# A change to a kernel

A Trainium2 kernel in Tile. Each change is traced through the code before it is run; then its result is given, and at the end why.

## The inputs

From the reference program:

~~~python
D_MODEL = 1024
BATCH = 1
SEQ = 1024
DEPTH = 1
H_R = 8
N_R = 64
C_R = H_R * N_R
DECAY_LORA = 64
AAA_LORA = 64
GATE_LORA = 128
RW_SIZES = (C_R, C_R, C_R, DECAY_LORA, AAA_LORA, GATE_LORA)
RW_COLS = sum(RW_SIZES)
LNX_EPS = 64e-5
H_M = 4
DK_M = 64
DV_M = 128
C_MQK = H_M * DK_M
C_MV = H_M * DV_M
ML_SIZES = (C_MQK, C_MQK, C_MV, C_MV, H_M, H_M)
ML_COLS = sum(ML_SIZES)
QK_CONV = 4
CHUNK = 64
GATE_CAP = 15.0
N_IN = RW_COLS + ML_COLS
D_MIX = C_R + C_MV
D_FF = 2816
FFN_CONV = 3
NORM_EPS = 1e-6
_first_inputs = first_inputs
_narrow_inputs = first_inputs
DEPTH_2 = 2
HEAD_DIM = 64
A_HEADS = 4
B_HEADS = 6
C_Q_HEADS = 6
C_KV_HEADS = 2
C_GROUP = C_Q_HEADS // C_KV_HEADS
A_W = A_HEADS * HEAD_DIM
B_W = B_HEADS * HEAD_DIM
C_W = C_Q_HEADS * HEAD_DIM
C_KV_W = C_KV_HEADS * HEAD_DIM
Q_BLOCK = 128
BAND_BLOCK = 128
SWA_WINDOW = 128
DILATED_PATTERNS = ((128, 1), (512, 4), (2048, 16))
ROPE_THETA = 10000.0
RMS_EPS = 1e-6
IN_COLS = sum(SPLIT_SIZES)
def setup_inputs(seed=0):
    out = dict(first_inputs(seed))
    for name, value in second_inputs(seed + 1).items():
        if name != "x":
            out[name + "_2"] = value
    return out
def setup_inputs(seed=0):
    import zlib
    import numpy as np
    out = dict(_drawn_inputs(seed))
    spreads = {}
    factors = {'norm_g_2': 6.837, 'b_forget_2': 4.22, 'sinks_2': 8.0}
    for name, (base, spread) in spreads.items():
        noise = np.random.default_rng([zlib.crc32(name.encode()), seed]).standard_normal(out[name].shape)
        drawn = base * np.exp(spread * noise) if base else spread * noise
        out[name] = __import__('jax').numpy.asarray(drawn.astype(out[name].dtype))
    for name, factor in factors.items():
        out[name] = (out[name] * factor).astype(out[name].dtype)
    return out
~~~

## The kernel

This version passes the check below. Parts that the changes do not touch are left out, as marked.

~~~python
import math
from contextlib import ExitStack, contextmanager
import numpy as np
import concourse.bacc as bacc
import concourse.bass as bass
import concourse.tile as tile
from concourse import mybir
from concourse.bass_utils import run_bass_kernel_spmd
F32 = mybir.dt.float32
F32R = mybir.dt.float32r
F16 = mybir.dt.float16
BF16 = mybir.dt.bfloat16
I32 = mybir.dt.int32
AF = mybir.ActivationFunctionType
ALU = mybir.AluOpType
AX = mybir.AxisListType
PSUM = bass.MemoryType.PSUM
DRAM = bass.MemoryType.DRAM
T = 1024
D = 1024
NF = 22
NEG = -1.0e30
# ... lines 23 to 26 left out
NG = 6
PA = 56, 1, 48, 1
BF, BL = 0, 100
_PC = {}
_n = 0
for _name, _w in (("norm1", 8), ("norm2", 8), ("normf", 8), ("n2", 16), ("final", 8),
                  ("mu", 14), ("w0", 4), ("a0", 4), ("k_k", 4), ("k_a", 4), ("r_k", 4),
                  ("lnx_w", 4), ("lnx_b", 4), ("cw", 16), ("cb", 4), ("mh", 4),
                  ("fw", 66), ("fb", 22), ("gb", 1), ("bf", 2), ("sink", 12)):
    _PC[_name] = (_n, _w)
    _n += _w
NP = _n
_CC = {}
_n = 0
for _name, _w in (("ident", 128), ("triq", 128), ("trik", 128), ("am", 128),
                  ("lvl", 6 * 64), ("lvlx", 64), ("idc", 64), ("bones", 128), ("hsel", 2),
                  ("sel4", 512), ("stripb", 1024), ("stripc", 256), ("cos", 1024), ("sin", 1024)):
    _CC[_name] = (_n, _w)
    _n += _w
NC = _n
def constants():
    c = np.zeros((128, NC), np.float32)
    def put(name, a):
        o, w = _CC[name]
        c[:a.shape[0], o:o + w] = a
# ... lines 52 to 61 left out
        same = (s // (2 * n)) == (g // (2 * n))
# ... lines 63 to 90 left out
def merge(*streams):
    at = [((i + 0.5) / len(s), j, x) for j, s in enumerate(streams) for i, x in enumerate(s)]
    return [x for _, _, x in sorted(at, key=lambda a: a[:2])]
def free(stream):
    return [None] * len(stream)
def spread(stream, n):
    return [x for s in stream for x in [None] * n + [s]]
class Parts:
    def __init__(self, tile):
        self.of, self.n = tile, 0
    def tile(self, shape, dt, **kw):
        self.n += shape[1]
        return self.of[:, self.n - shape[1]:self.n]
class Kern:
    def __init__(self, tc, ap, stop=None, dbg=None):
        self.tc, self.nc, self.ap = tc, tc.nc, ap
        self.n = 0
        self.stop, self.dbg = stop, dbg or {}
        self.gm, self.paces, self.grp, self.brk, self.todo = [], [], None, True, []
    def t(self, pool, shape, tag, dt=F32, **kw):
        self.n += 1
        return pool.tile(shape, dt, tag=tag, name=f"{tag}_{self.n}", **kw)
    @contextmanager
    def pools(self, side=None, **kw):
        with ExitStack() as st:
            out = []
            for name, bufs in kw.items():
                self.n += 1
                if name.startswith("ps"):
                    out.append(st.enter_context(self.tc.tile_pool(name=f"{name}{self.n}", bufs=bufs, space=PSUM, side=side)))
                else:
                    out.append(st.enter_context(self.tc.tile_pool(name=f"{name}{self.n}", bufs=bufs, side=side)))
            yield out if len(out) > 1 else out[0]
    def par(self, name, j=0, n=1):
        o, _ = _PC[name]
        return self.pk[:, o + j:o + j + n]
    def cload(self, pool, name, parts=128):
        o, w = _CC[name]
        t = self.t(pool, [parts, w], "c_" + name)
        self.nc.sync.dma_start(t, self.ap["cst"][:parts, o:o + w])
        return t
    def act(self, out, in_, func=AF.Copy, bias=None, scale=1.0, **kw):
        self.brk = True
        if bias is None:
            return self.nc.scalar.activation(out, in_, func, scale=scale, **kw)
        else:
            return self.nc.scalar.activation(out, in_, func, bias=bias, scale=scale, **kw)
    def tt(self, out, a, b, op=ALU.mult, eng=None):
        self.brk = True
        (eng or self.nc.vector).tensor_tensor(out, a, b, op=op)
    def ts(self, out, a, s1, s2=None, op0=ALU.mult, op1=ALU.add, eng=None):
        self.brk = True
        if s2 is None:
            (eng or self.nc.vector).tensor_scalar(out, a, s1, None, op0=op0)
        else:
            (eng or self.nc.vector).tensor_scalar(out, a, s1, s2, op0=op0, op1=op1)
    def stt(self, out, a, s, b, op0=ALU.mult, op1=ALU.add, **kw):
        self.brk = True
        return self.nc.vector.scalar_tensor_tensor(out, a, s, b, op0=op0, op1=op1, **kw)
    def mm(self, out, lhsT, rhs, start=True, stop=True, **kw):
        return self.pe(self.nc.tensor.matmul(out, lhsT, rhs, start=start, stop=stop, **kw))
    def tr(self, out, in_, ident):
        return self.pe(self.nc.tensor.transpose(out, in_, ident))
    def rsqrt(self, pool, v, tag):
        sh = list(v.shape)
        y = self.t(pool, sh, tag + "y")
        q = self.t(pool, sh, tag + "q")
        self.ts(y.bitcast(I32), v.bitcast(I32), 1, op0=ALU.logical_shift_right)
        self.ts(y.bitcast(I32), y.bitcast(I32), -1.0, 1597463007.0)
        for _ in range(3):
            self.tt(q, y, y)
            self.stt(q, q, -0.5, v, op0=ALU.mult, op1=ALU.mult)
            self.stt(y, q, 1.5, y, op0=ALU.add, op1=ALU.mult)
        return y
    def wsplit(self, src, n=1024):
        hi = self.t(self.wp, [128, 1024], "whi", F32R)
        lw = self.t(self.wp, [128, 1024], "wlo", F32R)
        for o in range(0, n, 512):
            w = min(512, n - o)
            raw = self.t(self.wp, [128, 512], "wraw", bufs=3)
            self.nc.sync.dma_start(raw[:, :w], src[:, o:o + w])
            self.act(hi[:, o:o + w], raw[:, :w])
            self.tt(lw[:, o:o + w], raw[:, :w], hi[:, o:o + w], ALU.subtract, eng=self.nc.gpsimd if o else None)
        return hi, lw
    def mm3(self, acc, w, wsl, x, xsl, first, last):
        wh, wl = w[0][wsl], w[1][wsl]
        xh, xl = x[0][xsl], x[1][xsl]
        self.gm.append(self.mm(acc, wh, xh, start=first, stop=False))
        self.gm.append(self.mm(acc, wh, xl, start=False, stop=False))
        self.gm.append(self.mm(acc, wl, xh, start=False, stop=last))
    def few_split(self, pool, tag, wp, src, n, wtag="fw"):
        raw = self.t(pool, [128, 512], tag, bufs=1)[:, :320].rearrange("p (k c) -> p k c", c=40)
        self.nc.sync.dma_start(raw, src)
        w = self.t(wp, [128, 320], wtag, F32R, bufs=1).rearrange("p (k c) -> p k c", c=40)
        self.act(w, raw)
        self.tt(w[:, :, 32:32 + n], raw[:, :, 32:32 + n], w[:, :, 0:n], ALU.subtract)
        return w
    def few(self, pool, tag, w, n, act, out):
        acc = self.t(self.pp, [40, 512], "p")
        for k in range(8):
            for i in range(2):
                self.mm(acc, w[:, k], act[i][:, k], k + i == 0, k + i == 8)
        lo = self.t(pool, [n, 512], tag[0], bufs=tag[1])
        self.act(lo, acc[32:32 + n])
        self.tt(out, acc[0:n], lo, ALU.add)
    def proj(self, ps, src, acts, evac, kt=8, tag="acc"):
        w = self.wsplit(src, kt * 128)
        for hf in range(2):
            acc = self.t(ps, [128, 512], tag)
            for k in range(kt):
                self.mm3(acc, w, np.s_[:, k * 128:(k + 1) * 128], acts[hf], np.s_[:, k, :],
                         k == 0, k == kt - 1)
            self.flush()
            evac(hf, acc)
    def flush(self):
        todo, self.todo = self.todo, []
        for f in todo:
            f()
    def new_act(self, pool):
        return (self.t(pool, [128, 8, 512], "act", F32R), self.t(pool, [128, 8, 512], "act", F32R))
    def split(self, hi, lo, src, scale=None, lo_eng=None):
        if scale is None:
            self.act(hi, src)
            self.tt(lo, src, hi, ALU.subtract, eng=lo_eng)
        else:
            self.act(hi, src, scale=scale)
            self.stt(lo, src, scale, hi, op0=ALU.mult, op1=ALU.subtract)
    def run(self):
        tc, nc, ap = self.tc, self.nc, self.ap
        with self.pools(cst=1) as cp:
# ... lines 221 to 228 left out
            self.dp = tc.tile_pool(name="dram", bufs=1, space=DRAM)
            with self.dp as self.dp:
                self.whole()
    def dram(self, shape, tag):
        self.n += 1
        return self.dp.tile(shape, F32, name=f"{tag}_{self.n}", tag=f"{tag}_{self.n}")
    def whole(self):
        self.rf = self.t(self.cp, [128, 2, 4], "rf")
        self.mks = ExitStack()
        self.mk = self.mks.enter_context(self.pools(side="right", mk=1))
        with self.pools(wp=2, psp=2) as (self.wp, self.pp):
            yd = [[self.dram([128, 4, 512], "yd") for _ in range(2)] for _ in range(2)]
            self.block1(yd)
            self.apply_pace()
    def block1(self, yd):
# ... lines 244 to 250 left out
        RW = [12, 13] + list(range(12))
        ML = list(range(14, 26))
        right = ExitStack()
        with self.pools(stg=2, bcp=1, a1=2, psl=1) as (stg, bcp, a1, psl):
            BC = self.t(bcp, [128, 2, 512], "BC")
            acts = [None, self.new_act(a1)]
            cwh = self.t(bcp, [128, 20], "cwh")
            self.ts(cwh, self.par("cw", 0, 20), 0.5)
            halo = self.t(bcp, [128, 4, 3], "halo")
            shalo = self.t(bcp, [128, 14], "shalo")
            omu = self.t(bcp, [128, 14], "omu")
            self.ts(omu, self.par("mu", 0, 14), -1.0, 1.0)
            def unit(j, halves, w=None, ps=None):
                w = w or self.wsplit(ap["w_in"][j])
                g, i = where[j]
                for hf in halves:
                    acc = self.gemm(w, acts[hf], ps=ps)
                    if j < 14:
                        rq = self.t(stg, [128, 513], "sh")
                        if hf == 0:
                            nc.vector.memset(rq[:, 0:1], 0.0)
                        else:
                            nc.vector.tensor_copy(rq[:, 0:1], shalo[:, j:j + 1])
                        self.tt(rq[:, 1:513], acc, BC[:, hf])
                        st = self.t(stg, [128, 512], "stage")
                        self.act(st, rq[:, 1:513], scale=omu[:, j:j + 1])
                        self.stt(st, rq[:, 0:512], self.par("mu", j), st)
                        if hf == 0:
                            nc.vector.tensor_copy(shalo[:, j:j + 1], rq[:, 512:513])
                        nc.sync.dma_start(g[:, i, hf * 512:hf * 512 + 512], st)
                        continue
                    st = self.t(stg, [128, 512], "stage")
                    if g is gQ:
                        rq = self.t(stg, [128, 515], "rq", bufs=1)
                        if hf == 0:
                            nc.vector.memset(rq[:, 0:3], 0.0)
                        else:
                            nc.vector.tensor_copy(rq[:, 0:3], halo[:, i])
                        self.tt(rq[:, 3:515], acc, BC[:, hf])
                        if hf == 0:
# ... lines 291 to 300 left out
            with self.pools(a0=2) as a0:
# ... lines 302 to 321 left out
                with self.pools(side="right", mr=1) as mr:
                    G = self.ml_gates(self.mk, mr, psl, gG)
# ... lines 324 to 326 left out
                R = dict(zip(names, right.enter_context(self.pools(side="right", **names))))
# ... lines 328 to 347 left out
        def ml1(mx, my, ps):
            gm = self.ml_blocks(range(4, 8), self.mk, mx, my, ps, G, gQ, gW, gO, yd[1])
            self.pace(gm, g2 + NC0, NCC)
# ... lines 351 to 363 left out
    def collect(self):
        self.grp, self.brk = [], True
        yield self.grp
        self.grp = None
    def pe(self, inst):
        if self.grp is not None:
            if self.brk:
                self.grp.append(inst)
                self.brk = False
            else:
                self.grp[-1] = inst
        return inst
    def pace(self, groups, start, n):
        self.paces.append((groups, start, n))
    def apply_pace(self):
        dep = mybir.DependencyInfo(mybir.DependencyClass.NoSync, mybir.DependencyReason.DATA)
        for groups, start, n in self.paces:
            for i, g in enumerate(groups):
                j = int(start + i * n)
                if g is not None and j < len(self.gm):
                    self.tc.add_manual_dep(self.gm[j].ins, g.ins.name, dep, reason="order")
    def first_load(self, xp, sp, hf, acts):
        cs = slice(hf * 512, hf * 512 + 512)
        st = self.stats(1)
        g = self.par("norm1", 0, 8)
        for k in range(8):
            x = self.t(xp, [128, 512], "x")
            self.nc.sync.dma_start(x, self.ap["xT"][k * 128:(k + 1) * 128, cs])
            self.act(acts[0][:, k], x, scale=g[:, k:k + 1])
            self.stt(acts[1][:, k], x, g[:, k:k + 1], acts[0][:, k], op0=ALU.mult, op1=ALU.subtract)
            self.stat_add(sp, st, x, [None])
        return st
    def first_scale(self, sp, ps, st, BC, hf):
        s = self.stat_sum(ps, "p", st)
        v = self.t(sp, [128, 4], "nv")
        self.ts(v, s[:, 0:4], 1.0 / D, 1e-6)
        bc = self.bcast(ps, "p", self.rsqrt(sp, v, "nr"))
        self.nc.vector.tensor_copy(BC[:, hf], bc)
    def gemm(self, w, act, tag="p", ps=None):
        acc = self.t(ps or self.pp, [128, 512], tag)
        for k in range(8):
            self.mm3(acc, w, np.s_[:, k * 128:(k + 1) * 128], act, np.s_[:, k, :], k == 0, k == 7)
        self.flush()
        return acc
    def rest(self, yd, right, ml1):
# ... lines 409 to 411 left out
        F = [None, None]
# ... lines 413 to 440 left out
    def ffn_pools(self, hf):
        return dict(fx=1, fg=3, fa=1, nrm=1, ol=2, cr=1, psd=1 if hf == 0 else 3)
    def half1(self, hf, P, ac, yd, xd):
# ... lines 444 to 468 left out
        for gi in range(NF // 2):
            G = []
# ... lines 471 to 528 left out
    def dump(self, xs, hf):
        for c in range(8):
            self.nc.sync.dma_start(self.dbg["xT"][c * 128:(c + 1) * 128, hf * 512:hf * 512 + 512], xs[:, c])
    def stats(self, n):
        return [None] * n
    def stat_add(self, sp, st, x, gains, two=False):
        for i, g in enumerate(gains):
            sc = 1.0 if g is None else g
            if st[i] is None:
                st[i] = self.t(sp, [128, 512], f"nacc{i}")
                self.act(st[i], x, AF.Square, scale=sc)
            else:
                sq = self.t(sp, [128, 512], f"nsq{i if two else 0}")
                self.act(sq, x, AF.Square, scale=sc)
                self.tt(st[i], st[i], sq, ALU.add, eng=self.nc.gpsimd if i and two else None)
    def stat_sum(self, ps, tag, st):
        s = self.t(ps, [128, 512], tag)
        for i, acc in enumerate(st):
            for tb in range(4):
                self.mm(s[:, 4 * i + tb:4 * i + tb + 1], acc[:, tb * 128:(tb + 1) * 128], self.ones[:, 0:1])
        return s
    def bcast(self, ps, tag, r):
        bc = self.t(ps, [128, 512], tag)
        for tb in range(4):
            self.tr(bc[:, tb * 128:(tb + 1) * 128], r[:, tb:tb + 1].to_broadcast([128, 128]), self.ident)
        return bc
    def scaled(self, sp, xs, g, bc, acts, behind=0):
        for k in range(8):
            with self.tc.high_priority(offset=-behind * (k + 1)):
                h = self.t(sp, [128, 512], "nh", bufs=2)
                self.stt(h, xs[:, k], g[:, k:k + 1], bc, op0=ALU.mult, op1=ALU.mult)
                self.split(acts[0][:, k], acts[1][:, k], h, lo_eng=self.nc.gpsimd if k % 2 else None)
    def norm_parts(self, sp, ps, tag, st):
        s = self.stat_sum(ps, tag, st)
        v = self.t(sp, [128, 4], "nv")
        self.ts(v, s[:, 0:4], 1.0 / D, 1e-6)
        r = self.rsqrt(sp, v, "nr")
        yield
        yield self.bcast(ps, tag, r)
    def norm_fin(self, sp, ps, tag, st, xs, g, acts):
        _, bc = self.norm_parts(sp, ps, tag, st)
        self.scaled(sp, xs, g, bc, acts)
# ... lines 571 to 585 left out
    def rwkv(self, R, gR, gK, gV, gL, yd):
        nc, ap = self.nc, self.ap
        k = {}
        rc = R["rc"]
        k["am"] = self.t(rc, [128, 128], "am16", F16)
        lvl = self.t(rc, [128, 6, 64], "lvl16", F16)
        lvx = self.t(rc, [128, 64], "lvlx16", F16)
        for name, dst in (("lvl", lvl.rearrange("p a b -> p (a b)")), ("lvlx", lvx), ("am", k["am"])):
            o_, w_ = _CC[name]
            raw = self.t(R["re"], [128, 4, 128], "t1").rearrange("p a b -> p (a b)")[:, 0:w_]
            nc.sync.dma_start(raw, ap["cst"][:, o_:o_ + w_])
            nc.vector.tensor_copy(dst, raw)
        k["lvl"], k["lvlx"] = lvl, lvx
        k["idc"] = self.cload(rc, "idc")
        k["bones"] = self.cload(rc, "bones")
        k["hsel"] = self.cload(rc, "hsel")
        k["id16"] = self.t(rc, [128, 64], "id16", F16)
        nc.vector.tensor_copy(k["id16"], k["idc"])
        k["wup"] = self.t(rc, [128, 512], "wup")
        nc.sync.dma_start(k["wup"], ap["w_up"])
        k["wug"] = self.t(rc, [128, 512], "wug")
        nc.sync.dma_start(k["wug"], ap["w_upg"])
        for n in ("GD", "XD", "ZD"):
            k[n] = self.t(rc, [128, 8, 128], n, F16)
            nc.vector.memset(k[n], 0.0)
        msk = self.t(rc, [128, 8, 64], "rmask", F16)
        nc.vector.memset(msk, 1.0)
        nc.vector.memset(msk[:, :, 0:1], 0.0)
        k["msk"] = msk
        k["wa0"] = self.t(rc, [128, 8], "wa0")
        self.ts(k["wa0"], self.par("w0", 0, 8), 0.5)
        S = self.t(R["r2"], [128, 4, 64], "S", bufs=3)
        nc.vector.memset(S, 0.0)
        self.rk = k
        units = {}
        def elem(u):
            with self.collect() as g:
                units[u] = self.rw_elem(R, u, gR, gK, gV, gL)
            return g
        def prep(u):
            with self.collect() as g:
                units[u].update(self.rw_prep(R, units[u]))
            return g
        def chain(u):
            with self.collect() as g:
                st["S"], st["y"] = self.rw_chain(R, units[u], st["S"])
            return g
        def out(u):
            with self.collect() as g:
                self.rw_out(R, units[u], st["y"], yd, u)
            return g
# ... lines 637 to 649 left out
    def rw_elem(self, R, u, gR, gK, gV, gL):
        nc = self.nc
        re, r2, r3, pe_ = R["re"], R["r2"], R["r3"], R["pse"]
        kc = self.rk
        gp = nc.gpsimd
        t0 = 128 * u
        def load(g, M):
            nc.sync.dma_start(M, g[:, :, t0:t0 + 128])
        L = self.t(re, [128, 2, 128], "ML")
        load(gL, L)
        tw = self.t(re, [64, 128], "tw")
        self.act(tw, L[0:64, 0], AF.Tanh)
        sg = self.t(r3, [128, 128], "sg")
        self.act(sg, L[:, 1], AF.Tanh, scale=0.5)
        self.ts(sg, sg, 0.5, 0.5)
        CUM = self.t(re, [128, 4, 128], "CUM")
        A = self.t(re, [128, 4, 128], "A")
        uw = self.t(pe_, [128, 4, 128], "e")
        for hp in range(4):
            self.mm(uw[:, hp], kc["wup"][0:64, hp * 128:hp * 128 + 128], tw)
        for hp in range(4):
            self.act(CUM[:, hp], uw[:, hp], AF.Tanh, bias=kc["wa0"][:, hp:hp + 1], scale=0.5)
        ua = self.t(pe_, [128, 4, 128], "e")
        for hp in range(4):
            self.mm(ua[:, hp], kc["wup"][64:128, hp * 128:hp * 128 + 128], L[64:128, 0])
        for hp in range(4):
            self.act(A[:, hp], ua[:, hp], AF.Tanh, bias=kc["wa0"][:, 4 + hp:5 + hp], scale=0.5)
        cdec = -0.5 * math.exp(-0.5)
        lw = self.t(re, [128, 4, 128], "t1")
        self.ts(lw, CUM, cdec, cdec)
        self.ts(A, A, 0.5, 0.5)
        fl = lambda x: x.rearrange("p a b -> p (a b)")
        nc.vector.tensor_tensor_scan(fl(CUM), fl(kc["msk"]), fl(lw), 0.0, op0=ALU.mult, op1=ALU.add)
        ch = lambda x: x.rearrange("p a (c t) -> p a c t", t=64)
        E1 = self.t(re, [128, 4, 2, 65], "E1")
        nc.vector.memset(E1[:, :, :, 0:1], 1.0)
        self.act(E1[:, :, :, 1:65], ch(CUM), AF.Exp)
        EN = CUM
        self.act(EN, CUM, AF.Exp, scale=-1.0)
        EC = self.t(r3, [128, 2, 4], "EC")
        nc.vector.tensor_copy(EC.rearrange("p c a -> p a c"), E1[:, :, :, 64])
        Kx = self.t(re, [128, 4, 128], "MK", bufs=2)
        load(gK, Kx)
        KA = self.t(re, [128, 4, 128], "KA")
        SQ = self.t(re, [128, 4, 128], "t1")
        for hp in range(4):
            self.act(KA[:, hp], Kx[:, hp], scale=self.par("k_k", hp))
        self.act(SQ, KA, AF.Square)
        ss = self.t(pe_, [128, 512], "e")
        for hp in range(4):
            self.mm(ss[:, 2 * hp:2 * hp + 2], SQ[:, hp], kc["hsel"])
        sv = self.t(re, [128, 8], "sv")
        self.ts(sv, ss[:, 0:8], 1e-24, op0=ALU.max)
        rn = self.rsqrt(re, sv, "rn")
        rnb = self.t(re, [128, 8, 64], "t1")
        self.act(rnb, rn[:, :, None].to_broadcast([128, 8, 64]))
        bc = self.t(pe_, [128, 4, 128], "e")
        for hp in range(4):
            self.tr(bc[:, hp], rnb[:, 2 * hp:2 * hp + 2].rearrange("p a b -> p (a b)"), self.ident)
        self.tt(KA, KA, bc)
        AR = self.t(r2, [128, 4, 2, 128], "AR")
        BK = self.t(re, [128, 4, 4, 64], "BK")
        self.tt(AR[:, :, :, 0:64], ch(KA), E1[:, :, :, 0:64])
        self.stt(KA, KA, -1.0, A, op0=ALU.mult, op1=ALU.mult)
        self.tt(BK[:, :, 1:3, :], ch(KA), ch(EN))
        K2 = self.t(re, [128, 4, 128], "t1")
        for hp in range(4):
            self.ts(K2[:, hp], A[:, hp], 1.0, self.par("k_a", hp), op0=ALU.subtract, op1=ALU.mult)
        self.stt(K2, K2, 1.0, Kx, op0=ALU.add, op1=ALU.mult)
        self.tt(BK[:, :, 0:4:3, :], ch(K2), ch(EN), eng=gp)
        Rx = self.t(re, [128, 4, 128], "MK", bufs=2)
        load(gR, Rx)
        self.tt(AR[:, :, :, 64:128], ch(Rx), E1[:, :, :, 1:65], eng=gp)
        V = self.t(re, [128, 4, 128], "V")
        load(gV, V)
        RK = A
        for hp in range(4):
            self.stt(RK[:, hp], Rx[:, hp], self.par("r_k", hp), K2[:, hp], op0=ALU.mult, op1=ALU.mult)
        bp = self.t(pe_, [128, 4, 128], "e")
        self.mm(fl(bp), kc["bones"], fl(RK))
        BON = self.t(r3, [128, 4, 128], "BON")
        self.tt(BON, bp, V)
        return dict(AR=AR, BK=BK, V=V, BON=BON, EC=EC, sg=sg)
    def rw_prep(self, R, U):
        nc = self.nc
        rx, r2, psm = R["rx"], R["r2"], R["psm"]
        kc = self.rk
        gp = nc.gpsimd
        AR, BK, V = U["AR"], U["BK"], U["V"]
        am = kc["am"]
        H = [slice(0, 64), slice(64, 128)]
        fl2 = lambda x: x.rearrange("p a b -> p (a b)")
        AA = self.t(rx, [128, 8, 2, 64], "AA")
        AM = self.t(r2, [128, 8, 2, 64], "AM")
        for g in range(2):
            apm = [self.t(psm, [128, 4, 128], "m") for _ in range(2)]
            for h2 in range(2):
                for c in range(2):
                    for hh in range(2):
                        self.mm(apm[hh][:, h2 * 2 + c], fl2(BK[H[hh], 2 * g + h2, 2 * c:2 * c + 2, :]),
                                AR[H[hh], 2 * g + h2, c, :])
            for T_, o in ((AA, 0), (AM, 64)):
                for hh in range(2):
                    h0 = hh * 4 + 2 * g
                    self.tt(T_[:, h0:h0 + 2].rearrange("p a c t -> p (a c) t"), apm[hh][:, :, o:o + 64],
                            am[:, None, o:o + 64].to_broadcast([128, 4, 64]))
        dg = lambda T_, i: T_[H[i], :, i * 64:i * 64 + 64]
        GD, XD, ZD = kc["GD"], kc["XD"], kc["ZD"]
        GT = self.t(rx, [128, 8, 64], "GT")
        for c in range(2):
            ur = H[1 - c]
            idb = kc["idc"][ur, None, :].to_broadcast([64, 8, 64])
            self.tt(dg(GD, 1 - c), idb, AA[ur, :, c, :], ALU.add)
            self.tt(GT[ur], idb, AA[ur, :, c, :], ALU.subtract)
        def prod(lhs, rhs):
            p = self.t(psm, [128, 8, 64], "m")
            for h in range(8):
                self.mm(p[:, h], lhs[:, h], rhs if len(rhs.shape) == 2 else rhs[:, h])
            return p
        def prod32(lhs, rhs):
            p = self.t(psm, [128, 8, 64], "m")
            for h in range(8):
                for ur in H:
                    self.mm(p[ur, h], lhs[ur, h], rhs[ur, h])
            return p
        bc8 = lambda m: m[:, None, :].to_broadcast([128, 8, 64])
        Y = self.t(rx, [128, 8, 64], "Y16", F16)
        self.tt(Y, prod(GD, kc["id16"]), bc8(kc["lvl"][:, 0]))
        X = self.t(rx, [128, 8, 64], "X16", F16)
        for i in range(2):
            self.tt(X[H[i]], dg(GD, i), bc8(kc["lvlx"])[H[i]])
            self.act(dg(XD, i), X[H[i]])
        UV = self.t(r2, [128, 2, 4, 128], "UV")
        pv = self.t(psm, [128, 4, 128], "m")
        for hp in range(4):
            self.tr(pv[:, hp], V[:, hp], self.ident)
        for c in range(2):
            self.act(UV[H[c], c], pv[H[c]])
        BT = self.t(r2, [128, 2, 4, 128], "BT")
        for c in range(2):
            pb = self.t(psm, [128, 4, 128], "m")
            for hp in range(4):
                self.tr(pb[:, hp], fl2(BK[:, hp, 2 * c:2 * c + 2, :]), self.ident)
            self.act(BT[:, c], pb)
        AV = self.t(r2, [128, 4, 128], "AV")
        pav = self.t(psm, [128, 4, 128], "m")
        for h in range(8):
            hh, hp = h // 4, h % 4
            for c in range(2):
                self.mm(pav[H[1 - c], hp, hh * 64:hh * 64 + 64], AA[H[c], h, c, :], UV[H[c], c, hp, hh * 64:hh * 64 + 64])
        self.act(AV, pav)
        for li in range(1, 6):
            Z = self.t(rx, [128, 8, 64], "Z16", F16)
            self.tt(Z, prod(GD, Y), bc8(kc["lvl"][:, li]))
            py = prod(XD, Z)
            for i in range(2):
                nc.vector.tensor_copy(dg(ZD, i), Z[H[i]])
            px = prod(ZD, X)
            if li < 5:
                Y = self.t(rx, [128, 8, 64], "Y16", F16)
                X = self.t(rx, [128, 8, 64], "X16", F16)
            else:
                YX = self.t(rx, [128, 8, 2, 64], "AA")
                Y, X = YX[:, :, 0], YX[:, :, 1]
            self.act(Y, py)
            self.act(X, px)
            if li < 5:
                for i in range(2):
                    self.act(dg(XD, i), X[H[i]])
        idb = bc8(kc["idc"])
        XB, EB = XD.bitcast(BF16), ZD.bitcast(BF16)
        Xb = self.t(rx, [128, 8, 64], "X16", F16).bitcast(BF16)
        self.act(Xb, X)
        for i in range(2):
            self.act(dg(XB, i), Xb[H[i]])
        E = self.t(rx, [128, 8, 64], "Z16", F16).bitcast(BF16)
        self.tt(E, idb, prod32(GT, Y), ALU.subtract)
        for i in range(2):
            nc.vector.tensor_copy(dg(EB, i), E[H[i]])
        self.tt(Y, Y, prod(XB, E), ALU.add)
        self.tt(X, X, prod(EB, Xb), ALU.add)
        pe = prod32(GT, Y)
        for i in range(2):
            self.tt(dg(EB, i), idb[H[i]], pe[H[i]], ALU.subtract)
        Xb = self.t(rx, [128, 8, 64], "X16", F16).bitcast(BF16)
        self.act(Xb, X)
        TT = self.t(r2, [128, 8, 64], "TT")
        self.tt(TT, X, prod(EB, Xb), ALU.add)
        return dict(AM=AM, UV=UV, AV=AV, TT=TT, BT=BT)
    def rw_chain(self, R, U, S):
        nc = self.nc
        rx, r2, psc = R["rx"], R["r2"], R["psc"]
        AR, EC, AM, UV, AV, TT, BT = (U[n] for n in ("AR", "EC", "AM", "UV", "AV", "TT", "BT"))
        H = [slice(0, 64), slice(64, 128)]
        P = self.t(psc, [128, 2, 8, 64], "P")
        states = []
        for c in range(2):
            ur = H[1 - c]
            for hp in range(4):
                for hh in range(2):
                    self.mm(P[ur, hh, hp], AR[H[hh], hp, c, 0:64], S[H[hh], hp])
            RH = self.t(rx, [128, 4, 2, 64], "RH")
            self.tt(RH[ur].rearrange("p a h t -> p h a t"), P[ur, :, 0:4],
                    AV[ur].rearrange("p a (h t) -> p h a t", t=64), ALU.add)
            for hp in range(4):
                for hh in range(2):
                    self.mm(P[ur, hh, hp], TT[ur, hh * 4 + hp], RH[ur, hp, hh])
            self.act(UV[ur, c].rearrange("p a (h t) -> p h a t", t=64), P[ur, :, 0:4])
            for hp in range(4):
                for hh in range(2):
                    self.mm(P[H[hh], 0, hp], BT[:, c, hp, H[hh]], UV[:, c, hp, H[hh]])
            Sn = self.t(r2, [128, 4, 64], "S", bufs=3)
            self.tt(Sn, S, P[:, 0, 0:4], ALU.add)
            self.tt(Sn, Sn, EC[:, c, :, None].to_broadcast([128, 4, 64]))
            states.append(S)
            S = Sn
        for hp in range(4):
            for hh, c in ((0, 0), (1, 1), (1, 0), (0, 1)):
                self.mm(P[H[c], hh, 4 + hp], AR[H[hh], hp, c, 64:128], states[c][H[hh], hp], hp == 0, False,
                        skip_group_check=True)
        for hp in range(4):
            for hh in range(2):
                for c in range(2):
                    self.mm(P[H[c], hh, 4 + hp], AM[:, hh * 4 + hp, c, :], UV[:, c, hp, H[hh]], False, hp == 3,
                            skip_group_check=True)
        YS = self.t(R["ro"], [128, 8, 64], "YS")
        self.act(YS.rearrange("p (a h) t -> p h a t", h=2), P[:, :, 4:8])
        return S, YS
    def rw_out(self, R, U, YS, yd, u):
# ... lines 879 to 882 left out
        nc.vector.tensor_reduce(mu, YS, axis=AX.X, op=ALU.add)
        self.ts(mu, mu, 1.0 / 64)
        self.tt(YS, YS, mu[:, :, None].to_broadcast([128, 8, 64]), ALU.subtract, eng=gp)
        YQ = self.t(ro, [128, 8, 64], "YQ")
        self.act(YQ, YS, AF.Square)
        va = self.t(ro, [128, 8], "yva")
        nc.vector.tensor_reduce(va, YQ, axis=AX.X, op=ALU.add)
        self.ts(va, va, 1.0 / 64, 64e-5)
        rs = self.rsqrt(ro, va, "yr")
        self.tt(YS, YS, rs[:, :, None].to_broadcast([128, 8, 64]), eng=gp)
        pyt = self.t(pe_, [128, 4, 128], "e")
        for hp in range(4):
            self.tr(pyt[:, hp], YS[:, 2 * hp:2 * hp + 2].rearrange("p a b -> p (a b)"), self.ident)
        YO = self.t(ro, [128, 4, 128], "YQ")
        for hp in range(4):
# ... lines 898 to 900 left out
        for hp in range(4):
# ... lines 902 to 905 left out
        sh = list(e.shape)
        d = self.t(pool, sh, tag + "d")
        self.ts(d, e, 2.0, op0=ALU.add)
# ... lines 909 to 917 left out
        self.stt(p, p, 1.0, s, op0=ALU.add, op1=ALU.mult)
        self.ts(p, p, 2.0)
        return p
    def ml_gates(self, mc, mr, psm, gG):
# ... lines 922 to 942 left out
        self.act(e, ng, AF.Exp, scale=-1.0)
# ... lines 944 to 948 left out
        I, LF, Mx = (self.t(mr, [4, T], n) for n in ("gI", "gF", "gM"))
# ... lines 950 to 954 left out
        nc.vector.tensor_tensor_scan(Mx, LF, I, 0.0, op0=ALU.add, op1=ALU.max)
        BM = self.t(mr, [4, T], "BM")
        nc.vector.tensor_tensor_scan(BM, msk.rearrange("p a b -> p (a b)"), LF, 0.0, op0=ALU.mult, op1=ALU.add)
        blk = lambda x: x.rearrange("p (c t) -> p c t", t=128)
        TK = self.t(mc, [128, 8, 4, 4], "TK")
        DEC = self.t(mc, [128, 4, 8], "DEC")
        def tokens(i, q):
            ptk = self.t(psm, [128, 8, 4], "p")
            for tb in range(8):
                self.tr(ptk[:, tb], q[:, tb * 128:(tb + 1) * 128], self.ident[0:4, 0:4])
            nc.vector.tensor_copy(TK[:, :, i], ptk)
# ... lines 966 to 986 left out
        self.act(Mx, Mx, AF.Exp, scale=-1.0)
        tokens(2, Mx)
        C = self.t(mc, [128, 2, 130], "C", bufs=2)
        nc.vector.memset(C, 0.0)
        return dict(bmd=bmd, TK=TK, DEC=DEC, trik=trik, C=C)
    def ml_blocks(self, blocks, mc, mx, my, psm, G, gQ, gW, gO, yd):
        with self.collect() as g:
            for tb in blocks:
                self.ml_block(tb, mc, mx, my, psm, G, gQ, gW, gO, yd)
        return g
    def ml_block(self, tb, mc, mx, my, psm, G, gQ, gW, gO, yd):
        nc = self.nc
        bmd, TK, DEC, trik = (G[n] for n in ("bmd", "TK", "DEC", "trik"))
        C = G["C"]
        t0 = tb * 128
        ts_ = slice(t0, t0 + 128)
        QK = self.t(my, [128, 4, 128], "QK")
# ... lines 1004 to 1012 left out
        SO = self.t(mx, [128, 4, 128], "SO")
        nc.sync.dma_start(SO, gO[:, :, ts_])
        self.act(SO, SO, AF.Tanh, scale=0.5)
        self.ts(SO, SO, 0.5, 0.5)
        DT = self.t(mx, [128, 4, 128], "DT")
# ... lines 1018 to 1025 left out
        KW = self.t(mx, [128, 4, 64], "KW")
        self.tt(KW, pk.rearrange("p j (h d) -> p (j h) d", d=64),
                TK[:, tb, 1, :, None].to_broadcast([128, 4, 64]))
        SD = self.t(mx, [128, 4, 128], "SD")
# ... lines 1030 to 1035 left out
        NUM = self.t(mx, [128, 4, 130], "NUM")
# ... lines 1037 to 1063 left out
        HN = self.t(mx, [128, 4, 128], "HN")
        self.tt(HN, NUM[:, :, 0:128], den.to_broadcast([128, 4, 128]))
        SQ = self.t(mx, [128, 4, 128], "th")
# ... lines 1067 to 1075 left out
        YO = self.t(mx, [128, 4, 128], "SD")
# ... lines 1077 to 1080 left out
    def proj_half(self, src, evac, acts, hf):
        evac(hf, self.gemm(self.wsplit(src), acts[hf]))
    def layer2(self, l, acts, xd):
        nc, ap = self.nc, self.ap
        W = ap["w_in2"][l]
# ... lines 1086 to 1135 left out
    def gates(self, l, acts, yd, mg, gy, gs, ps, m2):
        nc, ap = self.nc, self.ap
        W = ap["w_in2"][l]
        br = ((2, 3, ap["w_brb"][l], 1), (0, 2, ap["w_bra"][l], 0), (5, 3, ap["w_brc"][l], 2))
        for b_, (y0, ny, wb, bi) in enumerate(br):
            Y = []
# ... lines 1142 to 1154 left out
                def ev_g(hf, acc):
                    th = self.t(gs, [128, 512], "th", bufs=3)
                    self.act(th, acc, AF.Tanh, scale=0.5)
                    ths.append(th)
# ... lines 1159 to 1172 left out
    def attn(self, l, acts, yd, P):
        nc, ap = self.nc, self.ap
        c1, at, ak, av0, ast, app, av1, psS, pst, pso = P
        W = ap["w_in2"][l]
# ... lines 1177 to 1227 left out
        def vtok(first=False):
            shared["nV"] = shared.get("nV", 0) + 1
            V = self.t(av0 if shared["nV"] % 2 else av1, [128, 8, 2, 2, 64], "V", F32R)
            def ev(hf, acc):
                vf = self.t(at, [128, 512], "qf", bufs=3)
                self.act(vf, acc)
                self.todo.append(lambda: turn(hf, vf))
            def turn(hf, vf):
                pv = self.t(self.pp if first and hf == 0 else pst, [128, 4, 2, 64], "p" if first and hf == 0 else "t")
                for i in range(4):
                    self.tr(pv[:, i].rearrange("p a b -> p (a b)"), vf[:, i * 128:(i + 1) * 128], self.ident)
                bs = slice(hf * 4, hf * 4 + 4)
                self.act(V[:, bs, :, 0], pv)
                self.tt(V[:, bs, :, 1], pv, V[:, bs, :, 0], ALU.subtract)
            return ev, V
        def silu(y, yts):
            def ev(hf, acc):
                cs = slice(hf * 512, hf * 512 + 512)
                sz = self.t(app, [128, 512], "sz", bufs=1)
                self.act(sz, acc, AF.Tanh, scale=0.5)
                self.stt(sz, sz, 1.0, acc, op0=ALU.add, op1=ALU.mult)
                self.tt(yts[hf], yts[hf], sz)
                nc.sync.dma_start(yd[y][:, cs], yts[hf])
            return ev
        def attend(Q, Ks, V, strips, nkb0, diag, tq, sinks=None):
            yt = self.t(app, [128, 512], "yt", bufs=2)
            rd = self.t(ast, [128, 4, 2], "rd")
            for m in (0, 1):
                n0 = tq * 4 + 2 * m
                po = self.t(pso, [128, 2, 256], "o")
                for i in range(2):
                    P = []
# ... lines 1260 to 1327 left out
            R = self.t(pst, [128, 512], "t")
# ... lines 1329 to 1335 left out
        def forget_half(hf):
            fr = self.t(at, [4, 512], "qf", bufs=3)
            self.few(at, ("qf", 3), wf, 4, acts[hf], fr)
            nc.sync.dma_start(fd[:, hf * 512:hf * 512 + 512], fr)
# ... lines 1340 to 1365 left out
        def plan(kind, hp):
# ... lines 1367 to 1375 left out
            if kind == "C":
                if hp == 0:
                    shared["K"] = K
                K = shared["K"]
            return us, lambda: args(kind, hp, K, Q)
        def values(kind, hp):
            b0 = {"A": _A0, "B": _B0, "C": _C0}[kind]
            n = {"A": 2, "B": 3, "C": 3}[kind]
            return W[b0 + n + 1 if kind == "C" else b0 + 2 * n + hp], vtok(kind == "B" and hp == 0)
        def args(kind, hp, K, Q):
            if "V0" in shared:
                V = shared["V"] = shared.pop("V0")
# ... lines 1388 to 1390 left out
            V = shared["V"]
# ... lines 1392 to 1416 left out
        for p, (kind, hp) in enumerate(pairs):
# ... lines 1418 to 1440 left out
IN_SHAPES = {
# ... lines 1442 to 1448 left out
def _units(w, kt, nc_):
    k, c = w.shape
    n = c // (nc_ * 128)
    return np.ascontiguousarray(
        w.reshape(kt, 128, n, nc_ * 128).transpose(2, 1, 0, 3).reshape(n, 128, kt * nc_ * 128))
# ... lines 1454 to 1456 left out
    par = np.zeros((128, NP), np.float32)
    def put(name, a):
        c, w = _PC[name]
        par[:, c:c + w] = np.asarray(a).reshape(-1, 128).T
# ... lines 1461 to 1473 left out
    def few(a):
        t = np.zeros((128, 8, 40), np.float32)
        for c in (0, 32):
            t[:, :, c:c + a.shape[1]] = a.reshape(8, 128, -1).transpose(1, 0, 2)
        return t
# ... lines 1479 to 1492 left out
        qa, ka, va, fa, za, qb, kb, vb, zb, qc, kc, vc, zc, ga, gb, gc = s
# ... lines 1494 to 1503 left out
def kernel(**inputs):
    arrays = layout(inputs)
    nc = bacc.Bacc("TRN2", target_bir_lowering=False, num_devices=1)
    ap = {n: nc.dram_tensor("in_" + n, s, F32, kind="ExternalInput").ap() for n, s in IN_SHAPES.items()}
    ap["out"] = nc.dram_tensor("out", (D, T), F32, kind="ExternalOutput").ap()
    with tile.TileContext(nc, schedule_with_timeline_sim=True) as tc:
        Kern(tc, ap).run()
    r = run_bass_kernel_spmd(nc, [{"in_" + n: arrays[n] for n in IN_SHAPES}], core_ids=[0])
    return np.ascontiguousarray(r.results[0]["out"].T).reshape(1, T, D)
~~~

## The check

Each version is built for the chip and then run in the instruction-level simulator with its race detector on. The run must end, and the outputs must be finite and agree with the reference within bounds. A version can fail by a data race, a semaphore race, a deadlock, NaN or inf, wrong values, a read of memory that it has not written, or a refusal by the build. The simulator fills memory that was never written with NaN and refuses most reads of bytes that still belong to an earlier tile. Tile gives a tile its slot at its first write; tiles of one tag take their slots in the order in which the code first writes them, while other ready work may be reordered; a deadlock over slots is found when the kernel is built.

## Change 1, to the kernel above

~~~diff
--- before.py
+++ after.py
@@ -27,6 +27,7 @@
 NG = 6
 PA = 56, 1, 48, 1
 BF, BL = 0, 100
+CDEC = -0.5 * math.exp(-0.5)
 _PC = {}
 _n = 0
 for _name, _w in (("norm1", 8), ("norm2", 8), ("normf", 8), ("n2", 16), ("final", 8),
@@ -266,7 +267,7 @@
                 for hf in halves:
                     acc = self.gemm(w, acts[hf], ps=ps)
                     if j < 14:
-                        rq = self.t(stg, [128, 513], "sh")
+                        rq = self.t(stg, [128, 515], "rq", bufs=1)[:, 0:513]
                         if hf == 0:
                             nc.vector.memset(rq[:, 0:1], 0.0)
                         else:
@@ -375,6 +376,9 @@
         return inst
     def pace(self, groups, start, n):
         self.paces.append((groups, start, n))
+    def behind(self, inst, other):
+        dep = mybir.DependencyInfo(mybir.DependencyClass.NoSync, mybir.DependencyReason.DATA)
+        self.tc.add_manual_dep(inst.ins, other.ins.name, dep, reason="order")
     def apply_pace(self):
         dep = mybir.DependencyInfo(mybir.DependencyClass.NoSync, mybir.DependencyReason.DATA)
         for groups, start, n in self.paces:
@@ -598,6 +602,11 @@
         k["lvl"], k["lvlx"] = lvl, lvx
         k["idc"] = self.cload(rc, "idc")
         k["bones"] = self.cload(rc, "bones")
+        k["cdec"] = self.t(rc, [128, 1], "cdec")
+        nc.vector.memset(k["cdec"], CDEC)
+        k["ka"] = self.t(rc, [128, 8], "ka")
+        self.ts(k["ka"][:, 0:4], self.par("k_a", 0, 4), 0.5)
+        self.ts(k["ka"][:, 4:8], self.par("k_a", 0, 4), -0.5, 1.0)
         k["hsel"] = self.cload(rc, "hsel")
         k["id16"] = self.t(rc, [128, 64], "id16", F16)
         nc.vector.tensor_copy(k["id16"], k["idc"])
@@ -674,10 +683,9 @@
             self.mm(ua[:, hp], kc["wup"][64:128, hp * 128:hp * 128 + 128], L[64:128, 0])
         for hp in range(4):
             self.act(A[:, hp], ua[:, hp], AF.Tanh, bias=kc["wa0"][:, 4 + hp:5 + hp], scale=0.5)
-        cdec = -0.5 * math.exp(-0.5)
+        cdec = CDEC
         lw = self.t(re, [128, 4, 128], "t1")
-        self.ts(lw, CUM, cdec, cdec)
-        self.ts(A, A, 0.5, 0.5)
+        self.act(lw, CUM, AF.Identity, bias=kc["cdec"], scale=cdec)
         fl = lambda x: x.rearrange("p a b -> p (a b)")
         nc.vector.tensor_tensor_scan(fl(CUM), fl(kc["msk"]), fl(lw), 0.0, op0=ALU.mult, op1=ALU.add)
         ch = lambda x: x.rearrange("p a (c t) -> p a c t", t=64)
@@ -688,7 +696,7 @@
         self.act(EN, CUM, AF.Exp, scale=-1.0)
         EC = self.t(r3, [128, 2, 4], "EC")
         nc.vector.tensor_copy(EC.rearrange("p c a -> p a c"), E1[:, :, :, 64])
-        Kx = self.t(re, [128, 4, 128], "MK", bufs=2)
+        Kx = self.t(re, [128, 4, 128], "MK")
         load(gK, Kx)
         KA = self.t(re, [128, 4, 128], "KA")
         SQ = self.t(re, [128, 4, 128], "t1")
@@ -710,21 +718,22 @@
         AR = self.t(r2, [128, 4, 2, 128], "AR")
         BK = self.t(re, [128, 4, 4, 64], "BK")
         self.tt(AR[:, :, :, 0:64], ch(KA), E1[:, :, :, 0:64])
-        self.stt(KA, KA, -1.0, A, op0=ALU.mult, op1=ALU.mult)
-        self.tt(BK[:, :, 1:3, :], ch(KA), ch(EN))
+        self.stt(KA, A, 1.0, KA, op0=ALU.add, op1=ALU.mult)
+        self.stt(BK[:, :, 1:3, :], ch(KA), -0.5, ch(EN), op0=ALU.mult, op1=ALU.mult)
         K2 = self.t(re, [128, 4, 128], "t1")
         for hp in range(4):
-            self.ts(K2[:, hp], A[:, hp], 1.0, self.par("k_a", hp), op0=ALU.subtract, op1=ALU.mult)
-        self.stt(K2, K2, 1.0, Kx, op0=ALU.add, op1=ALU.mult)
+            self.act(K2[:, hp], A[:, hp], AF.Identity, bias=kc["ka"][:, 4 + hp:5 + hp], scale=kc["ka"][:, hp:hp + 1])
+        self.tt(K2, K2, Kx)
         self.tt(BK[:, :, 0:4:3, :], ch(K2), ch(EN), eng=gp)
-        Rx = self.t(re, [128, 4, 128], "MK", bufs=2)
+        Rx = self.t(re, [128, 4, 128], "MK")
         load(gR, Rx)
         self.tt(AR[:, :, :, 64:128], ch(Rx), E1[:, :, :, 1:65], eng=gp)
         V = self.t(re, [128, 4, 128], "V")
         load(gV, V)
         RK = A
         for hp in range(4):
-            self.stt(RK[:, hp], Rx[:, hp], self.par("r_k", hp), K2[:, hp], op0=ALU.mult, op1=ALU.mult)
+            self.act(RK[:, hp], Rx[:, hp], scale=self.par("r_k", hp))
+        self.tt(RK, RK, K2)
         bp = self.t(pe_, [128, 4, 128], "e")
         self.mm(fl(bp), kc["bones"], fl(RK))
         BON = self.t(r3, [128, 4, 128], "BON")
@@ -739,8 +748,8 @@
         am = kc["am"]
         H = [slice(0, 64), slice(64, 128)]
         fl2 = lambda x: x.rearrange("p a b -> p (a b)")
-        AA = self.t(rx, [128, 8, 2, 64], "AA")
-        AM = self.t(r2, [128, 8, 2, 64], "AM")
+        AM = self.t(r2, [128, 8, 2, 128], "AM")
+        AA = AM[:, :, :, 0:64]
         for g in range(2):
             apm = [self.t(psm, [128, 4, 128], "m") for _ in range(2)]
             for h2 in range(2):
@@ -748,11 +757,10 @@
                     for hh in range(2):
                         self.mm(apm[hh][:, h2 * 2 + c], fl2(BK[H[hh], 2 * g + h2, 2 * c:2 * c + 2, :]),
                                 AR[H[hh], 2 * g + h2, c, :])
-            for T_, o in ((AA, 0), (AM, 64)):
-                for hh in range(2):
-                    h0 = hh * 4 + 2 * g
-                    self.tt(T_[:, h0:h0 + 2].rearrange("p a c t -> p (a c) t"), apm[hh][:, :, o:o + 64],
-                            am[:, None, o:o + 64].to_broadcast([128, 4, 64]))
+            for hh in range(2):
+                h0 = hh * 4 + 2 * g
+                self.tt(AM[:, h0:h0 + 2].rearrange("p a c t -> p (a c) t"), apm[hh],
+                        am[:, None, :].to_broadcast([128, 4, 128]))
         dg = lambda T_, i: T_[H[i], :, i * 64:i * 64 + 64]
         GD, XD, ZD = kc["GD"], kc["XD"], kc["ZD"]
         GT = self.t(rx, [128, 8, 64], "GT")
@@ -791,19 +799,12 @@
             for hp in range(4):
                 self.tr(pb[:, hp], fl2(BK[:, hp, 2 * c:2 * c + 2, :]), self.ident)
             self.act(BT[:, c], pb)
-        AV = self.t(r2, [128, 4, 128], "AV")
-        pav = self.t(psm, [128, 4, 128], "m")
-        for h in range(8):
-            hh, hp = h // 4, h % 4
-            for c in range(2):
-                self.mm(pav[H[1 - c], hp, hh * 64:hh * 64 + 64], AA[H[c], h, c, :], UV[H[c], c, hp, hh * 64:hh * 64 + 64])
-        self.act(AV, pav)
         for li in range(1, 6):
             Z = self.t(rx, [128, 8, 64], "Z16", F16)
             self.tt(Z, prod(GD, Y), bc8(kc["lvl"][:, li]))
             py = prod(XD, Z)
             for i in range(2):
-                nc.vector.tensor_copy(dg(ZD, i), Z[H[i]])
+                self.act(dg(ZD, i), Z[H[i]])
             px = prod(ZD, X)
             if li < 5:
                 Y = self.t(rx, [128, 8, 64], "Y16", F16)
@@ -825,7 +826,7 @@
         E = self.t(rx, [128, 8, 64], "Z16", F16).bitcast(BF16)
         self.tt(E, idb, prod32(GT, Y), ALU.subtract)
         for i in range(2):
-            nc.vector.tensor_copy(dg(EB, i), E[H[i]])
+            self.act(dg(EB, i), E[H[i]])
         self.tt(Y, Y, prod(XB, E), ALU.add)
         self.tt(X, X, prod(EB, Xb), ALU.add)
         pe = prod32(GT, Y)
@@ -835,11 +836,11 @@
         self.act(Xb, X)
         TT = self.t(r2, [128, 8, 64], "TT")
         self.tt(TT, X, prod(EB, Xb), ALU.add)
-        return dict(AM=AM, UV=UV, AV=AV, TT=TT, BT=BT)
+        return dict(AM=AM, UV=UV, TT=TT, BT=BT)
     def rw_chain(self, R, U, S):
         nc = self.nc
         rx, r2, psc = R["rx"], R["r2"], R["psc"]
-        AR, EC, AM, UV, AV, TT, BT = (U[n] for n in ("AR", "EC", "AM", "UV", "AV", "TT", "BT"))
+        AR, EC, AM, UV, TT, BT = (U[n] for n in ("AR", "EC", "AM", "UV", "TT", "BT"))
         H = [slice(0, 64), slice(64, 128)]
         P = self.t(psc, [128, 2, 8, 64], "P")
         states = []
@@ -847,30 +848,38 @@
             ur = H[1 - c]
             for hp in range(4):
                 for hh in range(2):
-                    self.mm(P[ur, hh, hp], AR[H[hh], hp, c, 0:64], S[H[hh], hp])
+                    i = self.mm(P[ur, hh, hp], AM[H[c], hh * 4 + hp, c, 0:64], UV[H[c], c, hp, H[hh]], hp == 0, False,
+                                skip_group_check=True)
+                    if c and hp == 0:
+                        self.behind(i, last)
+            for hp in range(4):
+                for hh in range(2):
+                    self.mm(P[ur, hh, hp], AR[H[hh], hp, c, 0:64], S[H[hh], hp], False, hp == 3, skip_group_check=True)
             RH = self.t(rx, [128, 4, 2, 64], "RH")
-            self.tt(RH[ur].rearrange("p a h t -> p h a t"), P[ur, :, 0:4],
-                    AV[ur].rearrange("p a (h t) -> p h a t", t=64), ALU.add)
+            self.act(RH[ur].rearrange("p a h t -> p h a t"), P[ur, :, 0:4])
             for hp in range(4):
                 for hh in range(2):
                     self.mm(P[ur, hh, hp], TT[ur, hh * 4 + hp], RH[ur, hp, hh])
-            self.act(UV[ur, c].rearrange("p a (h t) -> p h a t", t=64), P[ur, :, 0:4])
+            self.act(UV[ur, c].rearrange("p a (h t) -> p h a t", h=2), P[ur, :, 0:4])
+            o = 4 - 4 * c
             for hp in range(4):
                 for hh in range(2):
-                    self.mm(P[H[hh], 0, hp], BT[:, c, hp, H[hh]], UV[:, c, hp, H[hh]])
+                    last = self.mm(P[H[hh], 0, o + hp], BT[:, c, hp, H[hh]], UV[:, c, hp, H[hh]])
             Sn = self.t(r2, [128, 4, 64], "S", bufs=3)
-            self.tt(Sn, S, P[:, 0, 0:4], ALU.add)
+            self.tt(Sn, S, P[:, 0, o:o + 4], ALU.add)
             self.tt(Sn, Sn, EC[:, c, :, None].to_broadcast([128, 4, 64]))
             states.append(S)
             S = Sn
         for hp in range(4):
             for hh, c in ((0, 0), (1, 1), (1, 0), (0, 1)):
-                self.mm(P[H[c], hh, 4 + hp], AR[H[hh], hp, c, 64:128], states[c][H[hh], hp], hp == 0, False,
-                        skip_group_check=True)
+                i = self.mm(P[H[c], hh, 4 + hp], AR[H[hh], hp, c, 64:128], states[c][H[hh], hp], hp == 0, False,
+                            skip_group_check=True)
+                if hp == 0:
+                    self.behind(i, last)
         for hp in range(4):
             for hh in range(2):
                 for c in range(2):
-                    self.mm(P[H[c], hh, 4 + hp], AM[:, hh * 4 + hp, c, :], UV[:, c, hp, H[hh]], False, hp == 3,
+                    self.mm(P[H[c], hh, 4 + hp], AM[:, hh * 4 + hp, c, 64:128], UV[:, c, hp, H[hh]], False, hp == 3,
                             skip_group_check=True)
         YS = self.t(R["ro"], [128, 8, 64], "YS")
         self.act(YS.rearrange("p (a h) t -> p h a t", h=2), P[:, :, 4:8])
~~~

### Trace

1. Hunks in order.
- a. Module constant `CDEC`.
- b. `unit`: the `j < 14` tile moves from tag "sh" to tag "rq" in `stg`, [128,515], bufs=1, sliced to 513.
- c. New `behind`, a NoSync ordering edge.
- d. `rwkv`: new `k["cdec"]` [128,1] and `k["ka"]` [128,8] in `rc`.
- e. `rw_elem`: `lw` on ScalarE; `A` stays raw tanh.
- f. `Kx`, `Rx`, tag "MK", lose `bufs=2`.
- g. `KA`, `BK[:, :, 1:3]`, `K2`, `RK` rewritten.
- h. `rw_prep`: `AM` becomes [128,8,2,128] in `r2`, `AA` is a view of it; one masked multiply per `hh`.
- i. `AV`, `pav` removed.
- j. Copies into `ZD`, `EB` move to ScalarE.
- k. `rw_chain`: AA·V accumulates in `P`; `RH` is a ScalarE copy; the state update writes slots `o + hp`; `behind` edges.

2. Hunk b. Does one slot deadlock? Within a half, `rq` is written and then read by `act`, `stt` and the `shalo` copy, and none of them needs a later "rq" tile. Shape and bufs equal the `gQ` branch's `rq`. Column 0 comes from memset or `shalo`, columns 1:513 from `tt`, and nothing reads 513:515.

3. Hunks d, e, g, with a = (t+1)/2 and t the raw tanh in `A`.
- `lw = Identity(cdec*CUM + cdec)` is the old `ts`.
- Old BK was −KA·a·EN; new is `KA*(t+1)` times −0.5 times EN, the same. `AR[..., 0:64]` reads `KA` before it is overwritten.
- Old K2 was (1+(a−1)k_a)·Kx = (0.5·k_a·t + 1 − 0.5·k_a)·Kx. `ka[:, 0:4]` = 0.5·k_a and `ka[:, 4:8]` = −0.5·k_a + 1 give exactly that.
- `RK = A` is overwritten after the `K2` activations and the `KA` stt have read it; Tile tracks that write-after-read. `RK` = Rx·r_k·K2.
- `cdec` and `ka` are written in `rwkv` before `elem` is defined. The Trainium skill, ScalarE: Activation LUTs, allows scale and bias as [128,1] pointers.

4. Hunk g, operand shape. `self.stt(BK[:, :, 1:3, :], ch(KA), -0.5, ch(EN), ...)` moves this write from `tensor_tensor` to `scalar_tensor_tensor`. The output has free dims 4 (step 256), 2 (step 64), 64 (step 1). The inner two merge into one run of 128, and the contiguous inputs merge fully. The unchanged `stt` calls in `rw_elem` use [128,4,128]. After merging the pattern has two free dims; whether the builder merges is not printed, and the Trainium skill does not say what rank this instruction takes. All operands start at partition 0. This stays an open risk.

5. Hunk f. Can `Rx` get a slot with one buffer? The last reader of `Kx` is `self.tt(K2, K2, Kx)`, which precedes `load(gR, Rx)` and needs nothing from `Rx`. `Rx` is finished at the `RK` activations, before the next unit's `Kx`. The `bufs` of `re` is in lines left out; one slot suffices.

6. Hunk h, i. `apm[hh]` is one full bank, [128,4,128]; `am` columns 0:64 masked AA and 64:128 masked AM, so one multiply writes both halves. (a c) merges because a steps 256 and c steps 128. Tag "AA" in `rx` now holds only `YX`. Space per `r2` buffer: `AM` grows 4096 B, `AV` frees 2048 B; "sh" frees 2×2052 B and "MK" possibly 2048 B. Pool depths are left out, so no total can be formed. `AM` already lived in `r2` until the chain, so `AA` outlives its new reads.

7. Hunk j. `Z` is F16 and `E` BF16, SBUF to SBUF; a copy through fp32 is exact, and the off-diagonal zeros from the memset are untouched.

8. Hunk k, layout. `P` is [128,2,8,64] fp32, 4096 B: `hh` picks the bank, the slot picks 64 columns. The Trainium skill, PSUM — Partial Sum Buffer, states that a first-flagged matmul clears the bits of the whole bank on the quadrants it writes, and that unflagged ones overwrite where clear and add where set.
- c=0, `ur` = 64:128: hp 0 starts in banks 0 and 1 and clears quadrants 2–3; hp 1..3 overwrite; the AR·S loop adds. The sum equals old `P + AV`, with `AA[H[c], h, c]` and `UV[H[c], c, hp, H[hh]]` indexed as before.
- The update for c=0 writes bank 0, slots 4..7, each with start. Bits are cleared, data kept, and `Sn` reads `P[:, 0, 4:8]`.
- c=1, `ur` = 0:64: a later c=0 start in bank 0, quadrants 0–1 would clear this group. `behind(i, last)` ties its two hp 0 matmuls after the last c=0 update. The earlier update matmuls, and hp 1..3 of the group, have no explicit edge; they rest on Tile keeping same-bank TensorE writes of one tile in queue order.
- The update for c=1 writes slots 0..3 after `UV[ur, 1]` was copied out. The output group overwrites slots 4..7 after `Sn` of c=0 read them, and starts behind `last`.
The flags give right values under that order.

9. Hunk k, row tiles. The stationary operand's start partition is the row tile. The same PSUM page warns that two TensorE writes from different row tiles into one bank × quadrant collide unless software synchronises them; queue order is not enough.
- Old code: `AR[H[hh]]` writes bank `hh`, so row 0 goes to bank 0 and row 64 to bank 1. The `TT[ur]` matmuls, which use one row tile for both banks, came after the VectorE `RH` step, a semaphore apart.
- New code, c=0: `AM[H[0], ...]` is row tile 0 and writes `P[64:128, hh, hp]` for both banks. The last one issued is hp 3, hh 1: bank 1, quadrants 2–3, columns 192:256.
- The next loop issues hp 0, hh 0 (row 0, bank 0), then hp 0, hh 1: `AR[64:128, 0, 0, 0:64]`, row tile 64, into bank 1, quadrants 2–3. All are 64×64 tiles, so tiles (0,64) and (64,64) can run together.
- c=1: `AM[H[1]]` is row 64 into banks 0 and 1, quadrants 0–1. The AR loop opens with row 0 into bank 0, quadrants 0–1, two instructions after the row-64 write there.

10. Does any line close step 9? No other engine touches `P` between the two loops. `skip_group_check=True` adds no wait. `behind` is NoSync and links different instructions. The wait of the AR matmuls for `S` is on VectorE and says nothing of those `AM` matmuls finishing. The unchanged output loop pairs `(hh, c)` so that a bank only sees its own row tile; its following `AM[:, ...]` matmuls take all 128 rows, so no disjoint row tile exists there. The new pair has disjoint rows, one bank, the same quadrants and no semaphore. It occurs in the first `rw_chain` call, c=0, bank 1.

11. Weighing. Steps 2, 3, 5, 7 and 8 close on printed lines. Steps 4 and 6 leave a possible build refusal that rests on unseen limits and totals. Step 9 holds on every schedule: a row-0 and a row-64 matmul write one bank and quadrant pair with only queue order between them. The forecast is a PSUM bank conflict reported as a data race, with a build refusal second.

Verdict before the run: it fails with a data race (chance of passing: 24 in 100).

### Result

The version failed with a data race.

~~~text
PsumBankConflict: PSUM bank conflict (core 0): PE WRITE(P_352_1665) and the earlier PE WRITE(P_352_1665) both use PSUM bank 5, partitions 64-95, and nothing orders them: the earlier instruction is PE instruction #624 and engine PE is only synchronized with PE instructions through #596. PSUM collision: two Tensor Engine matmuls from different row tiles (stationary operands at SBUF partitions 0 and 64, tiling mode 64x64) write the same PSUM bank quadrant (partitions 64-127 and 64-127) without ordering. The PE array runs different row tiles of one tiling mode concurrently; on trn2 this is NRT error 1004 (PSUM_COLLISION) at 4 or more fp32 columns per matmul and silently wrong sums at 1-2 columns.
Prior Instruction I-1673 :  PE Matmult out=[dt.float32@P_352_1665_set+66240:[[1024, 64], [1, 64]]] in=[dt.float32@UV_283_1286_set+448:[[1024, 64], [1, 64]], dt.float32@AM_274_1240_set+1792:[[2048, 64], [1, 64]]] start_tensor_calc=False stop_tensor_calc=False tile_size=(64, 64) tile_position=(0, 64) 
Current Instruction I-1675 :  PE Matmult out=[dt.float32@P_352_1665_set+66048:[[1024, 64], [1, 64]]] in=[dt.float32@S_247_1139_set+16384:[[256, 64], [1, 64]], dt.float32@AR_267_1214_set+65536:[[1024, 64], [1, 64]]] start_tensor_calc=False stop_tensor_calc=False tile_size=(64, 64) tile_position=(64, 64) 
~~~

## Trying a fix

Step 9 found this: I-1673 is the `AM[H[0]]` matmul (hp 3, hh 1), I-1675 the `AR[H[1]]` matmul (hp 0, hh 1). The repair gives the AM operand all 128 rows, with zeros in the half of `UV` that `rw_chain` fills later.

~~~diff
--- before.py
+++ after.py
@@ -794,4 +794,5 @@
         for c in range(2):
             self.act(UV[H[c], c], pv[H[c]])
+            nc.vector.memset(UV[H[1 - c], c], 0.0)
         BT = self.t(r2, [128, 2, 4, 128], "BT")
         for c in range(2):
@@ -849,5 +850,5 @@
             for hp in range(4):
                 for hh in range(2):
-                    i = self.mm(P[ur, hh, hp], AM[H[c], hh * 4 + hp, c, 0:64], UV[H[c], c, hp, H[hh]], hp == 0, False,
+                    i = self.mm(P[ur, hh, hp], AM[:, hh * 4 + hp, c, 0:64], UV[:, c, hp, H[hh]], hp == 0, False,
                                 skip_group_check=True)
                     if c and hp == 0:
~~~

The AM matmuls now span every row, so no disjoint row tile remains beside the AR matmuls; afterwards each bank sees only its own AR row tile. The added rows multiply finite `AM` values by written zeros, and the ScalarE copy replaces those zeros after the reads. No tile or space is added. The remaining risk is a second fault later in `rw_chain`, chiefly start flags that rest on TensorE order; a pass is likely. Chance of passing: 80 in 100.

The patched version passed the check.

The run confirms that the full-row `AM` matmuls and the zeros in `UV` remove the conflict with right values; it was not run on a chip. The patch cures the fault and keeps AA·V accumulating in `P`. It gives up the 64-row contraction for one over 128 rows and adds two memsets that those matmuls wait for. Neither hunk was tested alone.

## Why change 1 failed

The deciding rule comes from the message: row tiles of one tiling mode run concurrently. The Trainium skill, PSUM — Partial Sum Buffer, agrees and leaves the synchronisation to software. With 64 columns per matmul, overlap on trn2 means error 1004 (not run on a chip). Before the change the `pav` loop sent its two row tiles to opposite partition halves of its own tile, and `AV` was added on VectorE.

The trace in hindsight. Step 9 decided it, and the message bears it out. Three remarks are false, and none affects the verdict. Step 4 speaks of unchanged `stt` calls on [128,4,128] in `rw_elem`, but the change rewrites or removes all three calls written there. Step 10 calls the output loop unchanged, but it gains `behind` edges; its pairing of `(hh, c)` is as before. The failing version built and ran as far as the conflict, which settles step 4's doubt about the `stt` operand shape and step 6's doubt about space. Step 6 rested on pool depths in left-out lines, and step 8 on how Tile orders same-bank matmuls, so step 11 wrongly counts step 8 among those that close on printed lines. The c=1 collision of step 9 was not reached as written. The patched version keeps the flags, slots and `behind` edges of step 8, and its outputs agree with the reference.

To carry over. When a change sends further matmuls over fewer than 128 rows into a PSUM bank, compare the start partition of each stationary operand per bank and quadrant. Two row tiles of one tiling mode writing one bank and quadrant need between them a semaphore wait, direct or through another engine, that covers the first, or an explicit drain, since TensorE queue order and NoSync edges do not separate them; a bank for each row tile, or an operand that spans all 128 rows, avoids the pair.
